# A change to a kernel

A Trainium2 kernel in Tile. Each change is traced through the code before it is run; then its result is given, and at the end why.

## The inputs

From the reference program:

~~~python
D_MODEL = 1024
BATCH = 1
SEQ = 256
DEPTH = 2
HEAD_DIM = 64
MOBA_HEADS = 8
MOBA_BLOCK = 256
MOBA_TOPK = 3
SB_HEADS = 8
MLA_HEADS = 8
MLA_Q_LORA = 256
MLA_KV_LORA = 128
MLA_NOPE = 64
MLA_ROPE = 32
MLA_V = 64
MLA_QK = MLA_NOPE + MLA_ROPE
ROPE_THETA = 500000.0
PARTIAL_ROT = HEAD_DIM // 4
Q_BLOCK = 128
D_FF = 2816
N_BRANCH = 3
BRANCH_W = 512
N_SUB = 3
EPS = 1e-6
MOBA_W = MOBA_HEADS * HEAD_DIM
SB_W = SB_HEADS * HEAD_DIM
SPLIT_1 = 3 * MOBA_W
SPLIT_2 = SPLIT_1 + 3 * SB_W
SPLIT_3 = SPLIT_2 + MLA_Q_LORA
SPLIT_4 = SPLIT_3 + MLA_KV_LORA
SPLIT_5 = SPLIT_4 + MLA_ROPE
N_IN = SPLIT_5 + N_BRANCH * D_MODEL
kernel_name = 'hybrid_moba_stickbreak_mla_macaron'
_drawn_inputs = setup_inputs
def setup_inputs(seed: int = 0) -> dict:
    key = jax.random.key(seed)
    ks = jax.random.split(key, 20)
    f32 = jnp.float32
    nrm = lambda k, shape, fan: jax.random.normal(k, shape, f32) * fan ** -0.5
    return {
        'x': jax.random.normal(ks[0], (BATCH, SEQ, D_MODEL), f32),
        'c': jax.random.normal(ks[1], (BATCH, D_MODEL), f32),
        'ada_w': 0.2 * nrm(ks[2], (DEPTH, D_MODEL, N_SUB * 3 * D_MODEL), D_MODEL),
        'ada_b': 0.01 * jax.random.normal(ks[3], (DEPTH, N_SUB * 3 * D_MODEL), f32),
        'norm_pre': 1.0 + 0.05 * jax.random.normal(ks[4], (DEPTH, N_SUB, D_MODEL), f32),
        'norm_post': 1.0 + 0.05 * jax.random.normal(ks[5], (DEPTH, N_SUB, D_MODEL), f32),
        'ffn_w_gate': nrm(ks[6], (DEPTH, 2, D_MODEL, D_FF), D_MODEL),
        'ffn_w_up': nrm(ks[7], (DEPTH, 2, D_MODEL, D_FF), D_MODEL),
        'ffn_w_down': nrm(ks[8], (DEPTH, 2, D_FF, D_MODEL), D_FF),
        'mix_w_in': nrm(ks[9], (DEPTH, D_MODEL, N_IN), D_MODEL),
        'mix_b_gate': 0.1 * jax.random.normal(ks[10], (DEPTH, N_BRANCH, D_MODEL), f32),
        'mla_q_norm': 1.0 + 0.05 * jax.random.normal(ks[11], (DEPTH, MLA_Q_LORA), f32),
        'mla_w_uq': nrm(ks[12], (DEPTH, MLA_Q_LORA, MLA_HEADS * MLA_QK), MLA_Q_LORA),
        'mla_kv_norm': 1.0 + 0.05 * jax.random.normal(ks[13], (DEPTH, MLA_KV_LORA), f32),
        'mla_w_ukv': nrm(ks[14], (DEPTH, MLA_KV_LORA, MLA_HEADS * (MLA_NOPE + MLA_V)), MLA_KV_LORA),
        'mix_w_branch': nrm(ks[15], (DEPTH, N_BRANCH, BRANCH_W, D_MODEL), BRANCH_W),
        'mix_w_out': nrm(ks[16], (DEPTH, D_MODEL, D_MODEL), D_MODEL),
    }
def setup_inputs(seed=0):
    import zlib
    import numpy as np
    out = dict(_drawn_inputs(seed))
    spreads = {}
    factors = {'mla_q_norm': 4.768}
    for name, (base, spread) in spreads.items():
        noise = np.random.default_rng([zlib.crc32(name.encode()), seed]).standard_normal(out[name].shape)
        drawn = base * np.exp(spread * noise) if base else spread * noise
        out[name] = __import__('jax').numpy.asarray(drawn.astype(out[name].dtype))
    for name, factor in factors.items():
        out[name] = (out[name] * factor).astype(out[name].dtype)
    return out
~~~

## The kernel

This version passes the check below.

~~~python
import math
from contextlib import ExitStack
import numpy as np
import concourse.bass as bass
import concourse.tile as tile
from concourse import mybir
from concourse._compat import with_exitstack
from concourse.masks import make_identity
F32 = mybir.dt.float32
F32R = mybir.dt.float32r
BF = mybir.dt.bfloat16
AF = mybir.ActivationFunctionType
OP = mybir.AluOpType
AX = mybir.AxisListType
D = 1024
S = 256
DFF = 2816
KC = D // 128
EPS = 1e-6
NEG = -1e30
@with_exitstack
def trunk(ctx, tc, x, c, vecs, ada_w, w_gate, w_up, w_down, w_in, w_uq, w_ukv, w_branch, w_out, rope, out):
    nc = tc.nc
    depth = ada_w.shape[0]
    PSUM = bass.MemoryType.PSUM
    const = ctx.enter_context(tc.tile_pool(name="const", bufs=1))
    res = ctx.enter_context(tc.tile_pool(name="res", bufs=1))
    rawp = ctx.enter_context(tc.tile_pool(name="rawp", bufs=2))
    hip = ctx.enter_context(tc.tile_pool(name="hip", bufs=6))
    lop = ctx.enter_context(tc.tile_pool(name="lop", bufs=6))
    adap = ctx.enter_context(tc.tile_pool(name="adap", bufs=2))
    small = ctx.enter_context(tc.tile_pool(name="small", bufs=2))
    psum = ctx.enter_context(tc.tile_pool(name="psum", bufs=1, space=PSUM))
    def ps(cols=S, rows=128, kind="lin"):
        t = psum.tile([128, 512], F32, name=kind, bufs={"lin": 4, "att": 3, "sum": 1}[kind])
        return t[:rows, :cols]
    ident = const.tile([128, 128], F32, name="ident")
    make_identity(nc, ident)
    identb = const.tile([128, 128], BF, name="identb")
    nc.vector.tensor_copy(identb, ident)
    onesn = {}
    for n in (D, 256, 128):
        onesn[n] = const.tile([128, 1], F32, name=f"ones{n}")
        nc.vector.memset(onesn[n], 1.0 / n)
    epst = const.tile([128, 1], F32, name="epst")
    nc.vector.memset(epst, EPS)
    scr_stack = ExitStack()
    scr = scr_stack.enter_context(tc.tile_pool(name="scr", bufs=1))
    zf = scr.tile([128, 128], F32, name="zf")
    nc.gpsimd.memset(zf, 0.0)
    mf = scr.tile([128, 128], F32, name="mf")
    nc.gpsimd.affine_select(out=mf, in_=zf, compare_op=OP.is_ge, fill=NEG, base=0,
                            pattern=[[-1, 128]], channel_multiplier=1)
    mask_qk = const.tile([128, 128], BF, name="mask_qk")
    nc.vector.tensor_copy(mask_qk, mf)
    mf2 = scr.tile([128, 128], F32, name="mf2")
    nc.gpsimd.affine_select(out=mf2, in_=zf, compare_op=OP.is_gt, fill=NEG, base=0,
                            pattern=[[1, 128]], channel_multiplier=-1)
    mask_kq = const.tile([128, 128], BF, name="mask_kq")
    nc.vector.tensor_copy(mask_kq, mf2)
    negones = const.tile([128, 128], F32, name="negones")
    nc.gpsimd.memset(negones, -1.0)
    negtri = const.tile([128, 128], F32, name="negtri")
    nc.gpsimd.affine_select(out=negtri, in_=negones, compare_op=OP.is_ge, fill=0.0, base=0,
                            pattern=[[-1, 128]], channel_multiplier=1)
    def table_after(name, *behind):
        with ExitStack() as es:
            for ins in behind:
                es.enter_context(tc.issue_after(ins.ins))
            nc.scalar.preload_act_table_set(name)
    LOG_EXP = "natural_log_exp_and_others"
    SQRT = "sqrt_and_others"
    nvec = [depth * 24, depth * 72, depth * 24, depth * 24, depth * 2, depth]
    vt = const.tile([128, sum(nvec)], F32, name="vecs")
    gpre, adab, gpost, bgate, qng, kvng = [vt[:, sum(nvec[:i]):sum(nvec[:i + 1])] for i in range(len(nvec))]
    adab = adab.rearrange("p (l n) -> p l n", l=depth)
    ropet = const.tile([128, 4, S], F32, name="ropet")
    xTt = res.tile([128, KC, S], F32, name="xT")
    xT = [xTt[:, k, :] for k in range(KC)]
    cb = const.tile([128, D], F32, name="cb")
    crow = scr.tile([1, D], F32, name="crow")
    one = scr.tile([1, 128], F32, name="one")
    nc.vector.memset(one, 1.0)
    nc.sync.dma_start(crow, c)
    for k in range(0, KC, 2):
        nc.sync.dma_start(xTt[:, k:k + 2, :], x[:, k:k + 2, :])
    nc.sync.dma_start(vt, vecs)
    for i in range(0, D, 512):
        p = ps(512)
        nc.tensor.matmul(p, one, crow[:, i:i + 512], start=True, stop=True)
        silu = nc.scalar.activation(cb[:, i:i + 512], p, AF.Silu)
    table_after(SQRT, silu)
    scr_stack.close()
    modc = const.tile([128, depth, 9, KC], F32, name="modc")
    def ada_dot(raw, l, i, k):
        nc.vector.scalar_tensor_tensor(raw, raw, 1.0, cb, op0=OP.mult, op1=OP.mult, accum_out=modc[:, l, i, k:k + 1])
    ada_todo = [(l, i, k) for l in range(depth) for i in range(9) for k in range(KC)][2 * KC:]
    ada_pos = [0]
    anchor = []
    def ada_until(l, s, part):
        n = min(24 * (3 * l + s) + int(24 * part), len(ada_todo))
        while ada_pos[0] < n:
            al, i, k = ada_todo[ada_pos[0]]
            raw = adap.tile([128, D], F32, name="ada")
            nc.sync.dma_start(raw, ada_w[al, i * D + k * 128:i * D + k * 128 + 128, :])
            with tc.issue_after(anchor[-1].ins):
                ada_dot(raw, al, i, k)
            if k == KC - 1:
                nc.vector.tensor_add(modc[:, al, i, :], modc[:, al, i, :], adab[:, al, i * KC:i * KC + KC])
            ada_pos[0] += 1
    hold = []
    def wsplit(src, kc, ncols, into=None, raws=None):
        step = max(1, min(kc, 1024 // ncols))
        src = src.rearrange("(k p) n -> p k n", p=128)
        if raws is None:
            raw = rawp.tile([128, kc, ncols], F32, name="raw")
            nc.sync.dma_start(raw, src)
            raws = [raw[:, a:min(kc, a + step), :] for a in range(0, kc, step)]
        else:
            for i, raw in enumerate(raws):
                nc.sync.dma_start(raw, src[:, i * step:(i + 1) * step, :])
        parts = []
        for a in range(0, kc, step):
            b = min(kc, a + step)
            if into is None:
                hi = hip.tile([128, b - a, ncols], F32R, name="whi")
                lo = lop.tile([128, b - a, ncols], F32R, name="wlo")
            else:
                hi, lo = [t[:, a:b, :] for t in into]
            with ExitStack() as es:
                for ins in hold:
                    es.enter_context(tc.issue_after(ins.ins))
                nc.scalar.copy(hi, raws[a // step])
                nc.vector.tensor_sub(lo, raws[a // step], hi.bitcast(F32))
            parts.append((hi, lo))
        return lambda i, k, cols=slice(None): parts[k // step][i][:, k % step, cols]
    def mm3(o, whi, wlo, ahi, alo, start, stop):
        nc.tensor.matmul(o, whi, ahi, start=start, stop=False)
        nc.tensor.matmul(o, whi, alo, start=False, stop=False)
        nc.tensor.matmul(o, wlo, ahi, start=False, stop=stop)
    def lin(o, w, wk, cols, act, ak, nk, start, stop):
        for k in range(nk):
            mm3(o, w(0, wk + k, cols), w(1, wk + k, cols), act(0, ak + k), act(1, ak + k),
                start and k == 0, stop and k == nk - 1)
    def mean_of(sqs, n, ahead=False, kind="sum"):
        t = ps(512, kind=kind)
        st = t[:, 0:2]
        for i, sq in enumerate(sqs):
            with tc.high_priority(offset=2000 if ahead and i == len(sqs) - 1 else 0):
                for h in range(2):
                    nc.tensor.matmul(st[:, h:h + 1], sq[:, h * 128:(h + 1) * 128], onesn[n],
                                     start=(i == 0 and h == 0), stop=(i == len(sqs) - 1), skip_group_check=True)
        return t
    def rstd_from(t, ahead=False):
        st = t[:, 0:2]
        with tc.high_priority(offset=2000 if ahead else 0):
            rs = small.tile([128, 2], F32, name="rs")
            ins = nc.scalar.activation(rs, st, AF.Sqrt, bias=epst)
            nc.vector.reciprocal(rs, rs)
            bc = t[:, 256:512]
            for h in range(2):
                nc.tensor.matmul(bc[:, h * 128:(h + 1) * 128], rs[:, h:h + 1].to_broadcast([128, 128]), ident,
                                 start=True, stop=True, skip_group_check=True)
        return bc, ins
    def rstd_of(sqs, n, ahead=False):
        return rstd_from(mean_of(sqs, n, ahead), ahead)
    def sum_sq(acc, src, first):
        if first:
            nc.scalar.activation(acc, src, AF.Square)
        else:
            sq = small.tile([128, S], F32, name="sq")
            nc.scalar.activation(sq, src, AF.Square)
            anchor[:] = [nc.vector.tensor_add(acc, acc, sq)]
    hTt = [res.tile([128, KC, S + 2], F32R, name=f"h{i}") for i in range(2)]
    hT = [[t[:, k, :] for k in range(KC)] for t in hTt]
    hact = lambda i, k: hT[i][k][:, :S]
    yT = res.tile([128, KC, S], F32, name="yT")
    sqp = res.tile([128, S], F32, name="sqp")
    sqx = res.tile([128, S], F32, name="sqx")
    sqm = res.tile([128, S], F32, name="sqm")
    sql = res.tile([128, S], F32, name="sql")
    def scale_col(l, s, acol, ks=slice(0, KC)):
        nc.vector.scalar_tensor_tensor(acol[:, ks], modc[:, l, 3 * s + 1, ks],
                                       1.0, gpre[:, (3 * l + s) * 8:(3 * l + s) * 8 + 8][:, ks], op0=OP.add, op1=OP.mult)
    def modulated(l, s, k, acol, rp):
        hi, lo = [t[k] for t in hT]
        t = small.tile([128, S], F32, name="pn", bufs=4)
        nc.vector.scalar_tensor_tensor(t, xT[k], acol[:, k:k + 1], rp, op0=OP.mult, op1=OP.mult)
        b = modc[:, l, 3 * s, k:k + 1]
        nc.scalar.activation(hi[:, :S], t, AF.Identity, bias=b)
        anchor[:] = [nc.vector.scalar_tensor_tensor(lo[:, :S], t, b, hi[:, :S].bitcast(F32),
                                                    op0=OP.add, op1=OP.subtract)]
    def enter(l, s, res_w, first):
        acol = small.tile([128, KC], F32, name="acol")
        scale_col(l, s, acol)
        ax, ay = small.tile([128, S], F32, name="sq"), sqx
        with tc.high_priority(offset=2000):
            nc.vector.tensor_scalar(ax, xT[0], acol[:, 0:1], None, op0=OP.mult)
            nc.vector.tensor_scalar(ay, yT[:, 0, :], acol[:, 0:1], None, op0=OP.mult)
        rs, _ = rstd_of([sqp, sqm, sql], D, True)
        bb = modc[:, l, 3 * s, :][:, :, None].to_broadcast([128, KC, 2])
        hi, lo = [t[:, :, S:S + 2] for t in hTt]
        nc.vector.tensor_copy(hi, bb)
        nc.vector.tensor_sub(lo, bb, hi.bitcast(F32))
        done = []
        for k in range(KC):
            hi, lo = hT[0][k], hT[1][k]
            with tc.high_priority(offset=2000):
                if k == 0:
                    nc.vector.tensor_mul(ay, ay, rs)
                    head = nc.vector.tensor_add(hi[:, :S], ay, ax)
                with tc.issue_after(head.ins) if k < 2 else ExitStack():
                    nc.vector.tensor_mul(yT[:, k, :], yT[:, k, :], rs)
                nc.vector.tensor_add(xT[k], xT[k], yT[:, k, :])
                if k > 0:
                    hold[:] = [nc.scalar.activation(hi[:, :S], xT[k], AF.Copy, scale=acol[:, k:k + 1])]
                last = nc.vector.scalar_tensor_tensor(lo[:, :S], xT[k], acol[:, k:k + 1], hi[:, :S].bitcast(F32),
                                               op0=OP.mult, op1=OP.subtract)
                sum_sq(sqx, xT[k], k == 0)
            order = [(t, i, j) for i, j in ((0, 0), (1, 0), (0, 1)) for t in first]
            for (p, w, cols), i, j in (order if k < KC - 1 else sorted(order, key=lambda o: first.index(o[0]))):
                done.append(nc.tensor.matmul(p, w(i, k, cols), (hi, lo)[j], start=(k == 0 and i == j == 0),
                                             stop=(k == KC - 1 and j == 1)))
        hold.append(last)
        with tc.high_priority(offset=2000):
            with tc.issue_after(done[96].ins):
                t = mean_of([sqx], D, True)
            bc, _ = rstd_from(t, True)
            rp = small.tile([128, S], F32, name="rpre", bufs=1)
            nc.scalar.copy(rp, bc)
        def finish(ks=slice(0, KC)):
            with tc.high_priority(offset=2000):
                for k in range(KC)[ks]:
                    modulated(l, s, k, acol, bc)
        return rp, finish
    def shift_col(p, scale=1.0):
        b = small.tile([128, 1], F32, name="shift", bufs=8)
        nc.vector.tensor_scalar(b, p[:, S:S + 1], scale, None, op0=OP.mult)
        return b
    def post_col(l, s, res_w):
        g = small.tile([128, KC], F32, name="gcol")
        nc.vector.scalar_tensor_tensor(g, modc[:, l, 3 * s + 2, :], 1.0,
                                       gpost[:, (3 * l + s) * 8:(3 * l + s) * 8 + 8], op0=OP.add, op1=OP.mult)
        if res_w != 1.0:
            nc.vector.tensor_scalar(g, g, res_w, None, op0=OP.mult)
        return g
    def out_tile(n, p, g):
        if n < KC - 1:
            if n < KC - 2:
                sum_sq(sqp, p, n == 0)
            else:
                nc.scalar.activation(sqm, p, AF.Square)
            nc.scalar.activation(yT[:, n, :], p, AF.Copy, scale=g[:, n:n + 1])
        else:
            nc.scalar.activation(sql, p, AF.Square)
            nc.vector.tensor_scalar(yT[:, n, :], p, g[:, n:n + 1], None, op0=OP.mult)
    NF = DFF // 128
    def ffn(l, f, s, res_w, opening=None, ahead=None):
        with ExitStack() as es:
            midp = es.enter_context(tc.tile_pool(name="mid", bufs=1))
            ftmp = es.enter_context(tc.tile_pool(name="ftmp", bufs=2))
            if opening is None:
                wdp = es.enter_context(tc.tile_pool(name="wdp", bufs=1))
            mid = [[midp.tile([128, S], F32R, name=f"mid{i}_{n}") for n in range(NF)] for i in range(2)]
            sg = {}
            last_silu = [None]
            def evac(src, n, p, r=None):
                if src == 0:
                    sg[n] = ftmp.tile([128, S], F32, name="sg", bufs=4) if r is None else yT[:, n, :]
                    if r is None:
                        last_silu[0] = nc.scalar.activation(sg[n], p[:, :S], AF.Silu)
                    else:
                        with tc.high_priority(offset=2000 if n < 3 else 0):
                            nc.vector.tensor_mul(sg[n], p[:, :S], r)
                            b = shift_col(p)
                        nc.scalar.activation(sg[n], sg[n], AF.Silu, bias=b)
                else:
                    m = ftmp.tile([128, S], F32, name="m")
                    if r is None:
                        nc.vector.tensor_mul(m, p[:, :S], sg[n])
                    else:
                        nc.vector.tensor_mul(m, p[:, :S], r)
                        nc.vector.scalar_tensor_tensor(m, m, shift_col(p), sg[n], op0=OP.add, op1=OP.mult)
                    nc.scalar.copy(mid[0][n], m)
                    anchor[:] = [nc.vector.tensor_sub(mid[1][n], m, mid[0][n].bitcast(F32))]
            W = (w_gate[l, f], w_up[l, f])
            ws = {(0, 0): ahead} if ahead else {}
            def weights(src, n):
                g, j = divmod(n - n0, 2)
                if (src, g) not in ws:
                    c0 = (n0 + 2 * g) * 128
                    ws[src, g] = wsplit(W[src][:, c0:min(c0 + 256, DFF)], KC, min(256, DFF - c0))
                return ws[src, g], slice(j * 128, j * 128 + 128)
            n0 = NO if opening else 0
            todo = [(src, n) for g in range(n0, NF, 2) for src in (0, 1) for n in range(g, min(g + 2, NF))]
            if opening is None:
                todo = ([(0, n) for n in range(6)] + [(1, n) for n in range(6)] + todo[12:])
                first = [(ps(S + 2, kind="lin" if i < 4 else "att"),) + weights(*t) for i, t in enumerate(todo[:6])]
                rp, finish = enter(l, s, res_w, first)
                evac(*todo[0], first[0][0], rp)
                finish()
                for i in range(1, 6):
                    evac(*todo[i], first[i][0], rp)
                todo = todo[6:]
            else:
                opening(W, evac)
            for i, (src, n) in enumerate(todo):
                ada_until(l, s, 0.9 * i / len(todo))
                p = ps()
                w, cols = weights(src, n)
                lin(p, w, 0, cols, hact, 0, KC, True, True)
                evac(src, n, p)
            table_after(SQRT, last_silu[0])
            mact = lambda i, k: mid[i][k]
            gc = post_col(l, s, 0.5)
            if opening is not None:
                wdp = es.enter_context(tc.tile_pool(name="wdp", bufs=1))
            for g in range(D // 256):
                pp = [ps(), ps()]
                for k0 in range(0, NF, 8):
                    kc = min(8, NF - k0)
                    w = wsplit(w_down[l, f][k0 * 128:(k0 + kc) * 128, g * 256:(g + 1) * 256], kc, 256,
                               [wdp.tile([128, kc, 256], F32R, name=f"wd{k0}_{i}") for i in range(2)] if g == 3 and k0 else None)
                    for j in range(2):
                        lin(pp[j], w, 0, slice(j * 128, (j + 1) * 128), mact, k0, kc, k0 == 0, k0 + kc == NF)
                for j in range(2):
                    out_tile(2 * g + j, pp[j], gc)
                ada_until(l, s, 1)
    def mixer(l, s, res_w):
        with ExitStack() as es:
            mp = es.enter_context(tc.tile_pool(name="mix", bufs=1))
            at = es.enter_context(tc.tile_pool(name="att", bufs=2))
            R = slice(64, 96)
            swap16 = [(i ^ 16) for i in range(32)]
            swap8 = [(i ^ 8) if i < 16 else i for i in range(32)]
            def win(c0, ncols):
                return wsplit(w_in[l][:, c0:c0 + ncols], KC, ncols)
            def rope_parts(xa, sh, shape, part, tab, mask):
                nc.vector.stream_shuffle(sh, xa, mask)
                C = ropet[part, tab, :]
                Sn = ropet[part, tab + 1, :]
                if len(shape) == 3:
                    C = C[:, None, :].to_broadcast(shape)
                    Sn = Sn[:, None, :].to_broadcast(shape)
                nc.vector.tensor_mul(sh, sh, Sn)
                nc.vector.tensor_mul(xa, xa, C)
            def rope_apply(xa, sh, shape, part, tab, mask):
                rope_parts(xa, sh, shape, part, tab, mask)
                nc.vector.tensor_add(xa, xa, sh)
            def sub_norm(src, nk, gcol, name):
                sq = small.tile([128, S], F32, name="sqs")
                for k in range(nk):
                    sum_sq(sq, src[:, k, :], k == 0)
                t = mean_of([sq], nk * 128, kind="att")
                yield
                rs, ins = rstd_from(t)
                hi = mp.tile([128, nk, S], F32R, name=name + "hi")
                lo = mp.tile([128, nk, S], F32R, name=name + "lo")
                for k in range(nk):
                    nc.vector.scalar_tensor_tensor(src[:, k, :], src[:, k, :], gcol[:, k:k + 1], rs,
                                                   op0=OP.mult, op1=OP.mult)
                    nc.scalar.copy(hi[:, k, :], src[:, k, :])
                    nc.vector.tensor_sub(lo[:, k, :], src[:, k, :], hi[:, k, :].bitcast(F32))
                yield (lambda i, k: (hi, lo)[i][:, k, :]), ins
            cols = [slice(0, 128), slice(128, 256)]
            def chunk_pieces(dst, c0, scale, done=0):
                ws = {}
                def piece(n):
                    if n // 2 not in ws:
                        ws[n // 2] = win(c0 + (n // 2) * 256, 256)
                    p = ps()
                    lin(p, ws[n // 2], 0, cols[n % 2], hact, 0, KC, True, True)
                    nc.scalar.activation(dst[:, n, :], p, AF.Copy, scale=scale)
                return [(2.6, lambda n=n: piece(n)) for n in range(done, 4)]
            def token_pieces(dst, c0):
                ws = {}
                def piece(g, t):
                    if g not in ws:
                        ws[g] = win(c0 + g * 256, 256)
                    w = ws[g]
                    p = ps()
                    ts = cols[t]
                    for k in range(KC):
                        mm3(p, hT[0][k][:, ts], hT[1][k][:, ts], w(0, k), w(1, k), k == 0, k == KC - 1)
                    nc.scalar.copy(dst[:, t, g * 256:(g + 1) * 256], p)
                return [(2.6, lambda g=g, t=t: piece(g, t)) for g in range(2) for t in range(2)]
            def gate_pieces(n, name, box):
                ws = {}
                def piece(m):
                    if m == 0:
                        box["g"] = mp.tile([128, 8, S], F32, name=name)
                    if m // 2 not in ws:
                        ws[m // 2] = win(3488 + n * D + (m // 2) * 256, 256)
                    p = ps()
                    lin(p, ws[m // 2], 0, cols[m % 2], hact, 0, KC, True, True)
                    b = 24 * l + 8 * n + m
                    nc.scalar.activation(box["g"][:, m, :], p, AF.Identity, bias=bgate[:, b:b + 1])
                    if m == KC - 1:
                        box["sig"] = nc.scalar.activation(box["g"], box["g"], AF.Sigmoid)
                        if n != 2:
                            table_after(LOG_EXP, box["sig"])
                return [(2.6, lambda m=m: piece(m)) for m in range(KC)]
            def branch_pieces(n, y, box, done=None):
                ws = {}
                def piece(m):
                    if m // 4 not in ws:
                        ws[m // 4] = wsplit(w_branch[l, n][:, (m // 4) * 512:(m // 4) * 512 + 512], 4, 512)
                    p = ps()
                    lin(p, ws[m // 4], 0, slice((m % 4) * 128, (m % 4) * 128 + 128), y["act"], 0, 4, True, True)
                    nc.vector.tensor_mul(box["g"][:, m, :], p, box["g"][:, m, :])
                    if done is not None:
                        done(m)
                return [(1.3, lambda m=m: piece(m)) for m in range(KC)]
            def weighted(y, po, wT, v, h):
                hd = slice(h * 64, h * 64 + 64)
                nc.tensor.matmul(y[po:po + 64, :], v[:, 0, hd], wT[:, 0:S], start=True, stop=False,
                                 skip_group_check=True)
                nc.tensor.matmul(y[po:po + 64, 128:S], v[:, 1, hd], wT[:, S:S + 128], start=False, stop=True,
                                 skip_group_check=True)
            def softmax_head(q, k):
                sc = ps(384, kind="att")
                nc.tensor.matmul(sc[:, 0:128], q[:, 0:128], k[:, 0:128], start=True, stop=False)
                nc.tensor.matmul(sc[:, 0:128], identb, mask_qk, start=False, stop=True)
                nc.tensor.matmul(sc[:, 128:384], q[:, 128:256], k[:, 0:256], start=True, stop=False,
                                 skip_group_check=True)
                nc.tensor.matmul(sc[:, 256:384], identb, mask_qk, start=False, stop=True, skip_group_check=True)
                nm = at.tile([128, 2], F32, name="nm", bufs=3)
                sm = at.tile([128, 2], F32, name="sm", bufs=3)
                P = at.tile([128, 384], F32, name="P", bufs=3)
                for t, cs in ((0, slice(0, 128)), (1, slice(128, 384))):
                    nc.vector.reduce_max(nm[:, t:t + 1], sc[:, cs], axis=AX.X, negate=True)
                    last_exp[0] = nc.scalar.activation(P[:, cs], sc[:, cs], AF.Exp, bias=nm[:, t:t + 1],
                                                       accum_out=sm[:, t:t + 1])
                r = at.tile([128, 2], F32, name="r", bufs=3)
                nc.vector.reciprocal(r, sm)
                for t, cs in ((0, slice(0, 128)), (1, slice(128, 384))):
                    anchor[:] = [nc.vector.tensor_scalar(P[:, cs], P[:, cs], r[:, t:t + 1], None, op0=OP.mult)]
                yield
                pt = ps(384, kind="att")
                for i in range(3):
                    nc.tensor.transpose(pt[:, i * 128:(i + 1) * 128], P[:, i * 128:(i + 1) * 128], ident)
                wT = at.tile([128, 384], F32, name="wT")
                nc.scalar.copy(wT, pt)
                yield wT
            def stick_head(q, k):
                z = ps(384, kind="att")
                nc.tensor.matmul(z[:, 0:256], k[:, 0:128], q[:, 0:256], start=True, stop=False,
                                 skip_group_check=True)
                nc.tensor.matmul(z[:, 256:384], k[:, 128:256], q[:, 128:256], start=False, stop=False,
                                 skip_group_check=True)
                nc.tensor.matmul(z[:, 0:128], identb, mask_kq, start=False, stop=False, skip_group_check=True)
                nc.tensor.matmul(z[:, 256:384], identb, mask_kq, start=False, stop=False, skip_group_check=True)
                e = at.tile([128, 384], F32, name="P", bufs=3)
                nc.scalar.activation(e, z, AF.Abs)
                nc.scalar.activation(e, e, AF.Exp, scale=-1.0)
                nc.scalar.activation(e, e, AF.Ln, bias=1.0)
                anchor[:] = [nc.vector.scalar_tensor_tensor(e, z, 0.0, e, op0=OP.max, op1=OP.add)]
                yield
                nc.tensor.matmul(z[:, 0:256], negtri, e[:, 0:256], start=False, stop=False, skip_group_check=True)
                nc.tensor.matmul(z[:, 128:256], negones, e[:, 256:384], start=False, stop=False,
                                 skip_group_check=True)
                nc.tensor.matmul(z[:, 256:384], negtri, e[:, 256:384], start=False, stop=True,
                                 skip_group_check=True)
                wT = at.tile([128, 384], F32, name="wT")
                nc.scalar.activation(wT, z, AF.Exp)
                yield wT
            last_exp = [None]
            def attend(fn, q, k, v, box, fill, lag):
                hi = mp.tile([128, 4, S], F32R, name="ybhi", bufs=2)
                lo = mp.tile([128, 4, S], F32R, name="yblo", bufs=2)
                box["act"] = lambda i, k: (hi, lo)[i][:, k, :]
                gens, wts, ys = {}, {}, {}
                NS = 9 + lag
                done, spent, total = 0, 0.0, sum(w for w, _ in fill)
                for t in range(NS):
                    h = t - lag - 1
                    if h >= 0:
                        if h % 2 == 0:
                            ys[h // 2] = ps(S, kind="sum")
                        y = ys[h // 2]
                        weighted(y, 64 * (h % 2), wts.pop(h), v, h)
                        if h % 2:
                            nc.scalar.copy(hi[:, h // 2, :], y)
                            nc.vector.tensor_sub(lo[:, h // 2, :], y, hi[:, h // 2, :].bitcast(F32))
                    if 0 <= t - lag < 8:
                        wts[t - lag] = next(gens.pop(t - lag))
                    if t < 8:
                        gens[t] = fn(q(t), k(t))
                        next(gens[t])
                    while done < len(fill) and (spent < total * (t + 1) / NS or t == NS - 1):
                        spent += fill[done][0]
                        fill[done][1]()
                        done += 1
                        progress()
            steps = [0]
            def progress():
                steps[0] += 1
                if steps[0] % 2 == 0:
                    ada_until(l, s, min(1.0, max(0, steps[0] - 14) / 54))
            wb = [win(1536 + 256 * i, 256) for i in range(3)]
            first = [(ps(S + 2, kind="lin" if i < 4 else "att"), wb[i // 2], cols[i % 2]) for i in range(6)]
            rp, finish = enter(l, s, res_w, first)
            qkb = mp.tile([128, 8, S], F32, name="km")
            vb = mp.tile([128, 2, 512], F32, name="vm")
            qka = mp.tile([128, 8, S], F32, name="qk")
            va = mp.tile([128, 2, 512], F32, name="v")
            def evac_first(i):
                p, dst, scale = first[i][0], qkb[:, i, :], 0.125 if i < 4 else 1.0
                with tc.high_priority(offset=2000 if i < 2 else 0):
                    nc.vector.tensor_mul(dst, p[:, :S], rp)
                    nc.scalar.activation(dst, dst, AF.Identity, bias=shift_col(p, scale), scale=scale)
            evac_first(0)
            finish(slice(0, 4))
            evac_first(1)
            finish(slice(4, 8))
            for i in range(2, 6):
                evac_first(i)
            for _, piece in chunk_pieces(qkb[:, 4:8], 2048, 1.0, 2):
                piece()
            cq, ckv, kr = yT[:, 0:2, :], yT[:, 2:3, :], yT[:, 3, :]
            wq, wk = win(3072, 256), win(3328, 160)
            for w, cs, dst in ((wq, cols[0], cq[:, 0, :]), (wq, cols[1], cq[:, 1, :]), (wk, cols[0], ckv[:, 0, :]),
                               (wk, slice(64, 160), kr[:96])):
                p = ps(S, dst.shape[0])
                lin(p, w, 0, cs, hact, 0, KC, True, True)
                nc.scalar.copy(dst, p)
            norms = []
            for i, (_, piece) in enumerate(token_pieces(vb, 2560)):
                piece()
                if i == 1:
                    norms = [sub_norm(cq, 2, qng[:, 2 * l:2 * l + 2], "cqn"),
                             sub_norm(ckv, 1, kvng[:, l:l + 1], "ckn")]
                    for n in norms:
                        next(n)
            (cqn, i0), (ckn, i1) = [next(n) for n in norms]
            table_after(LOG_EXP, i0, i1)
            krs = mp.tile([128, 4, S], F32, name="sh")[R, 0, :]
            rope_apply(kr[R], krs, [32, S], R, 2, swap16)
            krot = mp.tile([128, S], F32, name="krot")
            nc.vector.tensor_copy(krot[R], kr[R])
            def rope_half(qk, a):
                sh = mp.tile([128, 4, S], F32, name="sh")
                rope_apply(qk[:, 4 * a:4 * a + 4, :], sh, [128, 4, S], slice(0, 128), 0, swap8)
            qm, km, vm = yT, qkb, vb
            def up_pieces():
                ws = {}
                def w_of(name):
                    if name not in ws:
                        ws[name] = wsplit(w_uq[l], 2, 768) if name == "q" else wsplit(w_ukv[l], 1, 1024)
                    return ws[name]
                def q_up(h):
                    p = ps()
                    lin(p, w_of("q"), 0, slice(64 * h, 64 * h + 128), cqn, 0, 2, True, True)
                    for j in range(2):
                        nc.scalar.activation(qm[:64, h + j, :], p[64 * j:64 * j + 64], AF.Copy, scale=96 ** -0.5)
                def q_rot(a):
                    p = ps()
                    lin(p, w_of("q"), 0, slice(512 + 128 * a, 640 + 128 * a), cqn, 0, 2, True, True)
                    nc.scalar.activation(rot[:, a, :], p, AF.Copy, scale=96 ** -0.5)
                    if a == 1:
                        sh = mp.tile([128, 4, S], F32, name="sh")[:, 0:2, :]
                        rope_parts(rot, sh, [128, 2, S], slice(0, 128), 2, swap16)
                        for j in range(4):
                            part = slice(32 * j, 32 * j + 32)
                            nc.vector.tensor_add(qm[R].rearrange("p (a j) s -> p a j s", j=4)[:, :, j, :],
                                                 rot[part], sh[part])
                def k_up(h):
                    if h == 0:
                        nc.vector.tensor_copy(km[R], krot[R][:, None, :].to_broadcast([32, 8, S]))
                    p = ps()
                    lin(p, w_of("k"), 0, slice(64 * h, 64 * h + 128), ckn, 0, 1, True, True)
                    for j in range(2):
                        nc.scalar.copy(km[:64, h + j, :], p[64 * j:64 * j + 64])
                def v_up(t):
                    w = w_of("k")
                    vv = [w(i, 0, slice(512, 1024)) for i in range(2)]
                    p = ps(512)
                    mm3(p, ckn(0, 0)[:, cols[t]], ckn(1, 0)[:, cols[t]], vv[0], vv[1], True, True)
                    nc.scalar.copy(vm[:, t, :], p)
                rot = mp.tile([128, 2, S], F32, name="rot")
                return ([(0.65, lambda a=a: q_rot(a)) for a in range(2)]
                        + [(0.65, lambda h=h: q_up(h)) for h in range(0, 8, 2)]
                        + [(0.33, lambda h=h: k_up(h)) for h in range(0, 8, 2)]
                        + [(0.65, lambda t=t: v_up(t)) for t in range(2)])
            def of64(qk, c0):
                return lambda h: qk[64 * (h % 2):64 * (h % 2) + 64, c0 + h // 2, :]
            ga, gb, gc = {}, {}, {}
            yc, ya, yb = {}, {}, {}
            qa_p = chunk_pieces(qka[:, 0:4], 0, 0.125)
            ka_p = chunk_pieces(qka[:, 4:8], 512, 1.0)
            ropes = [(0, lambda a=a: rope_half(qka, a)) for a in range(2)]
            attend(stick_head, of64(qkb, 0), of64(qkb, 4), vb, yb,
                   qa_p + ka_p + ropes[:1] + token_pieces(va, 1024) + ropes[1:], 1)
            def add_a(m):
                nc.vector.tensor_add(gb["g"][:, m, :], gb["g"][:, m, :], ga["g"][:, m, :])
            attend(softmax_head, of64(qka, 0), of64(qka, 4), va, ya,
                   up_pieces() + gate_pieces(1, "ga", gb) + branch_pieces(1, yb, gb), 2)
            attend(softmax_head, lambda h: qm[:96, h, :], lambda h: km[:96, h, :], vm, yc,
                   gate_pieces(0, "gb", ga) + branch_pieces(0, ya, ga, add_a) + gate_pieces(2, "gb", gc), 2)
            table_after(SQRT, last_exp[0], gc["sig"])
            def add_c(m):
                g = gc["g"][:, m, :]
                nc.vector.tensor_add(g, g, gb["g"][:, m, :])
                nc.scalar.copy(hT[0][m][:, :S], g)
                nc.vector.tensor_sub(hT[1][m][:, :S], g, hT[0][m][:, :S].bitcast(F32))
            for _, piece in branch_pieces(2, yc, gc, add_c):
                piece()
            ada_until(l, s, 1)
            gcol = post_col(l, s, 1.0)
            for g in range(4):
                if g == 2:
                    ahead = wsplit(w_gate[l, 1][:, :256], KC, 256, raws=[mp.tile([128, 4, 256], F32, name=n) for n in ("v", "vm")])
                w = wsplit(w_out[l][:, g * 256:(g + 1) * 256], KC, 256,
                           [mp.tile([128, KC, 256], F32R, name=n) for n in (("ga", "gb"), ("km", "qk"))[g - 2]]
                           if g > 1 else None)
                pp = [ps(), ps()]
                for k0, nk in ((0, KC - 1), (KC - 1, 1)) if g == 0 else ((0, KC),):
                    for j in range(2):
                        lin(pp[j], w, k0, cols[j], hact, k0, nk, k0 == 0, k0 + nk == KC)
                for j in range(2):
                    out_tile(2 * g + j, pp[j], gcol)
                ada_until(l, s, 1)
        return ahead
    NO = 6
    def open_ada(k, pool):
        raw = pool.tile([128, 2, D], F32, name="oada", bufs=3)
        nc.sync.dma_start(raw, ada_w[0].rearrange("(i k p) n -> p k i n", p=128, k=KC)[:, k, 0:2, :])
        for i in range(2):
            ada_dot(raw[:, i, :], 0, i, k)
        nc.vector.tensor_add(modc[:, 0, 0:2, k], modc[:, 0, 0:2, k],
                             adab[:, 0].rearrange("p (i k) -> p i k", k=KC)[:, 0:2, k])
    def opening(W, evac):
        with tc.tile_pool(name="open", bufs=2) as op:
            with tc.high_priority(offset=2000):
                for k in range(0, KC, 2):
                    sq = yT[:, k:k + 2, :]
                    if k < 4:
                        nc.vector.tensor_mul(sq, xTt[:, k:k + 2, :], xTt[:, k:k + 2, :])
                    else:
                        nc.scalar.activation(sq, xTt[:, k:k + 2, :], AF.Square)
                    if k > 0:
                        nc.vector.tensor_add(yT[:, 0:2, :], yT[:, 0:2, :], sq)
                nc.vector.tensor_add(yT[:, 0, :], yT[:, 0, :], yT[:, 1, :])
                bc, _ = rstd_of([yT[:, 0, :]], D)
                rp = small.tile([128, S], F32, name="rpre", bufs=1)
                nc.scalar.copy(rp, bc)
            acol = small.tile([128, KC], F32, name="acol")
            banks = [ps(512, kind="lin" if j < 4 else "att") for j in range(NO)]
            def load(k):
                raw = rawp.tile([128, 2, NO * 128], F32, name="raw")
                for a in range(2):
                    nc.sync.dma_start(raw[:, a, :], W[a][k * 128:(k + 1) * 128, :NO * 128])
                parts = []
                for a in range(2):
                    hi = hip.tile([128, NO * 128], F32R, name="whi")
                    lo = lop.tile([128, NO * 128], F32R, name="wlo")
                    nc.scalar.copy(hi, raw[:, a, :])
                    nc.vector.tensor_sub(lo, raw[:, a, :], hi.bitcast(F32))
                    parts.append((hi, lo))
                return parts
            open_ada(0, op)
            parts = load(0)
            for k in range(KC):
                if k + 1 < KC:
                    ahead = load(k + 1)
                    open_ada(k + 1, op)
                with tc.high_priority(offset=2000 if k == 0 else 0):
                    scale_col(0, 0, acol, slice(k, k + 1))
                    modulated(0, 0, k, acol, rp)
                for j in range(NO):
                    for a in range(2):
                        o = banks[j][:, a * 256:(a + 1) * 256]
                        whi, wlo = [t[:, j * 128:(j + 1) * 128] for t in parts[a]]
                        last = k == KC - 1 and a == 1
                        for i, (wt, act) in enumerate(((whi, 0), (whi, 1), (wlo, 0))):
                            nc.tensor.matmul(o, wt, hact(act, k), start=(k == 0 and a == 0 and i == 0),
                                             stop=(last and i == 2), skip_group_check=True)
                parts = ahead
        nc.sync.dma_start(ropet, rope.rearrange("r p s -> p r s"))
        for j in range(NO):
            evac(0, j, banks[j][:, :256])
            evac(1, j, banks[j][:, 256:])
    for l in range(depth):
        ffn(l, 0, 0, 0.5, opening if l == 0 else None)
        ahead = mixer(l, 1, 0.5)
        ffn(l, 1, 2, 1.0, ahead=ahead)
    rs, _ = rstd_of([sqp, sqm, sql], D)
    for k in range(0, KC, 2):
        for j in range(k, k + 2):
            nc.vector.tensor_mul(yT[:, j, :], yT[:, j, :], rs)
            nc.vector.tensor_add(xT[j], xT[j], yT[:, j, :])
        nc.sync.dma_start(out[:, k:k + 2, :], xTt[:, k:k + 2, :])
def _rope_tables():
    def table(n_rot):
        inv = np.power(np.float32(500000.0), -np.arange(0, n_rot, 2, dtype=np.float32) / np.float32(n_rot))
        ang = np.arange(S, dtype=np.float32)[:, None] * inv[None, :].astype(np.float32)
        return np.cos(ang).T.astype(np.float32), np.sin(ang).T.astype(np.float32)
    r = np.zeros((4, 128, S), np.float32)
    r[0] = 1.0
    c, s = table(16)
    for h in (0, 64):
        r[0, h:h + 8] = c
        r[0, h + 8:h + 16] = c
        r[1, h:h + 8] = -s
        r[1, h + 8:h + 16] = s
    c, s = table(32)
    for h in range(0, 128, 32):
        r[2, h:h + 16] = c
        r[2, h + 16:h + 32] = c
        r[3, h:h + 16] = -s
        r[3, h + 16:h + 32] = s
    return r
def _layout(inp):
    def columns(a):
        return np.asarray(a).reshape(-1, 128)
    depth = inp['ada_w'].shape[0]
    x = np.asarray(inp['x']).reshape(S, KC, 128).transpose(2, 1, 0)
    vecs = np.concatenate([columns(inp[n]) for n in ('norm_pre', 'ada_b', 'norm_post', 'mix_b_gate',
                                                     'mla_q_norm', 'mla_kv_norm')]).T
    uq = np.asarray(inp['mla_w_uq']).reshape(depth, 256, 8, 96)
    ukv = np.asarray(inp['mla_w_ukv']).reshape(depth, 128, 8, 128)
    def parts(w):
        return np.concatenate([w[..., :64].reshape(depth, w.shape[1], -1), w[..., 64:].reshape(depth, w.shape[1], -1)],
                              axis=2)
    arrays = {'x': x, 'c': inp['c'], 'vecs': vecs, 'ada_w': np.asarray(inp['ada_w']).transpose(0, 2, 1)}
    for n in ('ffn_w_gate', 'ffn_w_up', 'ffn_w_down', 'mix_w_in'):
        arrays[n] = inp[n]
    arrays['mla_w_uq'], arrays['mla_w_ukv'] = parts(uq), parts(ukv)
    for n in ('mix_w_branch', 'mix_w_out'):
        arrays[n] = inp[n]
    arrays['rope'] = _rope_tables()
    return {n: np.ascontiguousarray(a) for n, a in arrays.items()}
def kernel(**inputs):
    import concourse.bacc as _bacc
    from concourse.bass_utils import run_bass_kernel_spmd as _run
    nc = _bacc.Bacc("TRN2", target_bir_lowering=False, num_devices=1)
    arrays, args = {}, []
    for name, a in _layout(inputs).items():
        arrays[f"in_{name}_dram"] = a
        args.append(nc.dram_tensor(f"in_{name}_dram", a.shape, mybir.dt.from_np(a.dtype), kind="ExternalInput").ap())
    args.append(nc.dram_tensor("out_0_dram", (128, KC, S), F32, kind="ExternalOutput").ap())
    with tile.TileContext(nc) as tc:
        trunk(tc, *args)
    r = _run(nc, [arrays], core_ids=[0])
    return np.ascontiguousarray(r.results[0]["out_0_dram"].transpose(2, 1, 0)).reshape(1, S, D)
~~~

## The check

Each version is built for the chip and then run in the instruction-level simulator with its race detector on. The run must end, and the outputs must be finite and agree with the reference within bounds. A version can fail by a data race, a semaphore race, a deadlock, NaN or inf, wrong values, a read of memory that it has not written, or a refusal by the build. The simulator fills memory that was never written with NaN and refuses most reads of bytes that still belong to an earlier tile. Tile gives a tile its slot at its first write; tiles of one tag take their slots in the order in which the code first writes them, while other ready work may be reordered; a deadlock over slots is found when the kernel is built. The race detector takes semaphore waits and drains, with what follows from them, as order. Queue order serves between TensorE's matmuls and transposes, except in the row-tile case below; on another engine it does not order a compute instruction's write after an earlier compute instruction's read, whatever the distance. It also counts as data races, when nothing orders them, two engines on one PSUM bank and 32-partition quadrant, reads included; two matmuls from different row tiles of one tiling mode into one bank and quadrant; and two Pool instructions in which different Q7 cores both read or both write the same 16 partitions, the cores being counted from each operand's start partition. A wait on an engine's compute instruction covers its earlier compute instructions. Most reads of SBUF or PSUM bytes last written under another tensor's name are refused, padding included.

## Change 1, to the kernel above

~~~diff
--- before.py
+++ after.py
@@ -93,7 +93,7 @@
     scr_stack.close()
     modc = const.tile([128, depth, 9, KC], F32, name="modc")
     def ada_dot(raw, l, i, k):
-        nc.vector.scalar_tensor_tensor(raw, raw, 1.0, cb, op0=OP.mult, op1=OP.mult, accum_out=modc[:, l, i, k:k + 1])
+        return nc.vector.scalar_tensor_tensor(raw, raw, 1.0, cb, op0=OP.mult, op1=OP.mult, accum_out=modc[:, l, i, k:k + 1])
     ada_todo = [(l, i, k) for l in range(depth) for i in range(9) for k in range(KC)][2 * KC:]
     ada_pos = [0]
     anchor = []
@@ -180,7 +180,7 @@
     sqm = res.tile([128, S], F32, name="sqm")
     sql = res.tile([128, S], F32, name="sql")
     def scale_col(l, s, acol, ks=slice(0, KC)):
-        nc.vector.scalar_tensor_tensor(acol[:, ks], modc[:, l, 3 * s + 1, ks],
+        return nc.vector.scalar_tensor_tensor(acol[:, ks], modc[:, l, 3 * s + 1, ks],
                                        1.0, gpre[:, (3 * l + s) * 8:(3 * l + s) * 8 + 8][:, ks], op0=OP.add, op1=OP.mult)
     def modulated(l, s, k, acol, rp):
         hi, lo = [t[k] for t in hT]
@@ -622,13 +622,6 @@
                 ada_until(l, s, 1)
         return ahead
     NO = 6
-    def open_ada(k, pool):
-        raw = pool.tile([128, 2, D], F32, name="oada", bufs=3)
-        nc.sync.dma_start(raw, ada_w[0].rearrange("(i k p) n -> p k i n", p=128, k=KC)[:, k, 0:2, :])
-        for i in range(2):
-            ada_dot(raw[:, i, :], 0, i, k)
-        nc.vector.tensor_add(modc[:, 0, 0:2, k], modc[:, 0, 0:2, k],
-                             adab[:, 0].rearrange("p (i k) -> p i k", k=KC)[:, 0:2, k])
     def opening(W, evac):
         with tc.tile_pool(name="open", bufs=2) as op:
             with tc.high_priority(offset=2000):
@@ -646,36 +639,62 @@
                 nc.scalar.copy(rp, bc)
             acol = small.tile([128, KC], F32, name="acol")
             banks = [ps(512, kind="lin" if j < 4 else "att") for j in range(NO)]
+            bias = adab[:, 0].rearrange("p (i k) -> p i k", k=KC)
             def load(k):
+                rows = slice(k * 128, (k + 1) * 128)
+                ada = [None, None]
+                for i in (1, 0):
+                    ada[i] = op.tile([128, D], F32, name=f"oada{i}", bufs=2)
+                    nc.sync.dma_start(ada[i], ada_w[0, i * D + k * 128:i * D + k * 128 + 128, :])
                 raw = rawp.tile([128, 2, NO * 128], F32, name="raw")
                 for a in range(2):
-                    nc.sync.dma_start(raw[:, a, :], W[a][k * 128:(k + 1) * 128, :NO * 128])
-                parts = []
-                for a in range(2):
-                    hi = hip.tile([128, NO * 128], F32R, name="whi")
-                    lo = lop.tile([128, NO * 128], F32R, name="wlo")
-                    nc.scalar.copy(hi, raw[:, a, :])
-                    nc.vector.tensor_sub(lo, raw[:, a, :], hi.bitcast(F32))
-                    parts.append((hi, lo))
-                return parts
-            open_ada(0, op)
-            parts = load(0)
+                    nc.sync.dma_start(raw[:, a, :], W[a][rows, :NO * 128])
+                return ada, raw
+            chain = []
+            def queue(fn, *args, **kw):
+                with tc.issue_after(chain[-1].ins) if chain else ExitStack():
+                    chain.append(fn(*args, **kw))
+            def split(raw, a):
+                hi = hip.tile([128, NO * 128], F32R, name="whi")
+                lo = lop.tile([128, NO * 128], F32R, name="wlo")
+                nc.scalar.copy(hi, raw[:, a, :])
+                queue(nc.vector.tensor_sub, lo, raw[:, a, :], hi.bitcast(F32))
+                return hi, lo
+            def low_part(k):
+                queue(nc.vector.scalar_tensor_tensor, hT[1][k][:, :S], pn[k], modc[:, 0, 0, k:k + 1],
+                      hT[0][k][:, :S].bitcast(F32), op0=OP.add, op1=OP.subtract)
+            loaded = [load(k) for k in range(2)]
+            pn = []
             for k in range(KC):
-                if k + 1 < KC:
-                    ahead = load(k + 1)
-                    open_ada(k + 1, op)
-                with tc.high_priority(offset=2000 if k == 0 else 0):
-                    scale_col(0, 0, acol, slice(k, k + 1))
-                    modulated(0, 0, k, acol, rp)
-                for j in range(NO):
-                    for a in range(2):
-                        o = banks[j][:, a * 256:(a + 1) * 256]
-                        whi, wlo = [t[:, j * 128:(j + 1) * 128] for t in parts[a]]
-                        last = k == KC - 1 and a == 1
-                        for i, (wt, act) in enumerate(((whi, 0), (whi, 1), (wlo, 0))):
-                            nc.tensor.matmul(o, wt, hact(act, k), start=(k == 0 and a == 0 and i == 0),
-                                             stop=(last and i == 2), skip_group_check=True)
-                parts = ahead
+                if 0 < k < KC - 1:
+                    loaded.append(load(k + 1))
+                ada, raw = loaded[k]
+                for i in (1, 0):
+                    queue(ada_dot, ada[i], 0, i, k)
+                if k > 0:
+                    low_part(k - 1)
+                queue(nc.vector.tensor_add, modc[:, 0, 0:2, k], modc[:, 0, 0:2, k], bias[:, 0:2, k])
+                if k > 0:
+                    parts = [split(raw, 0)]
+                queue(scale_col, 0, 0, acol, slice(k, k + 1))
+                if k > 0:
+                    parts.append(split(raw, 1))
+                pn.append(small.tile([128, S], F32, name="pn", bufs=4))
+                queue(nc.vector.scalar_tensor_tensor, pn[k], xT[k], acol[:, k:k + 1], rp, op0=OP.mult, op1=OP.mult)
+                hi, lo = [t[k][:, :S] for t in hT]
+                nc.scalar.activation(hi, pn[k], AF.Identity, bias=modc[:, 0, 0, k:k + 1])
+                if k == 0:
+                    parts = [split(raw, a) for a in range(2)]
+                if k == KC - 1:
+                    low_part(k)
+                ops = [(i, j, a) for i in range(3) for j in range(NO) for a in range(2)]
+                if k == KC - 1:
+                    ops.sort(key=lambda o: o[1:])
+                for i, j, a in ops:
+                    nc.tensor.matmul(banks[j][:, a * 256:(a + 1) * 256], parts[a][i == 1][:, j * 128:(j + 1) * 128],
+                                     (hi, hi, lo)[i], start=(k == 0 and a == 0 and i == 0),
+                                     stop=(k == KC - 1 and a == 1 and i == 2), skip_group_check=True)
+            anchor[:] = chain[-1:]
         nc.sync.dma_start(ropet, rope.rearrange("r p s -> p r s"))
         for j in range(NO):
             evac(0, j, banks[j][:, :256])
~~~

### Trace

1. The hunks in order.
 - `ada_dot` and `scale_col` gain a `return`; operands unchanged.
 - `open_ada` goes, with its tag `oada` (3 slots of [128, 2, 1024]).
 - `load(k)` now issues only DMAs, into `oada1`, `oada0` (2 slots each of [128, 1024]) and `raw`, and returns `ada, raw`.
 - `queue` chains VectorE instructions with `issue_after`; `split` makes one `whi`/`wlo` pair; `low_part(k)` writes `hT[1][k][:, :S]`.
 - The k loop is rewritten: `modulated` is replaced by inline instructions on `pn`, `hi` and a later `low_part`; matmul order becomes `ops`; `anchor` is set at the end.

2. Returns. `queue` appends `fn(...)` and later uses `chain[-1].ins`. Each queued callable must return its instruction: `ada_dot` and `scale_col` now do, and the others are `nc.vector` calls whose results the passing code already uses with `.ins` through `anchor[:] = [nc.vector.tensor_add(...)]`. Closed.

3. Space. The old `oada` held 3 × 8 KiB = 24 KiB per partition. The new pair holds 2 × 4 + 2 × 4 = 16 KiB. The `raw`, `whi`, `wlo` and `pn` shapes are those already used, `pn` with 4 slots. The pool shrinks, so no overflow arises here.

4. Slots of `oada0`, `oada1` and `raw`. `loaded = [load(k) for k in range(2)]` fills both slots. At k = 1, `loaded.append(load(2))` takes slot 0 again; its readers, the two `ada_dot` calls and `split(raw, a)` of k = 0, are already traced. At k = 4, load(5) follows the readers of load(3). At k = 6, load(7) is the last; at k = 7 nothing is loaded. Trips 0 to 7 all have an entry in `loaded`. No slot cycle is visible.

5. Coefficients. `ada_dot` for i = 1 and 0 writes `modc[:, 0, i, k]` through the accumulator output; the tensor_add then adds `bias[:, 0:2, k]`; `scale_col` reads `modc[:, 0, 1, k]` after that and writes `acol[:, k]`. At k = 1, `low_part(0)` sits between the dots and the add, but it reads `modc[:, 0, 0, 0:1]`, finished in trip 0. The indices agree with the removed `open_ada`. `rp` and `xT` have earlier writers. Values sound.

6. Weight parts. At k = 0 `parts` is made by `[split(raw, a) for a in range(2)]`; for k > 0 by the two `split` calls around `scale_col`. Both precede the trip's matmuls. `parts[a][i == 1]` gives whi, wlo, whi for i = 0, 1, 2, paired with `(hi, hi, lo)[i]`: whi·hi, wlo·hi, whi·lo. That is the right set of products. Six slots of `whi` cover three trips, each trip taking two.

7. PSUM flags. At k = 0 the order is i, then j, then a. The first matmul in bank j is (0, j, 0) with start set; (0, j, 1) finds its columns' bits clear and overwrites, as the Trainium skill's PSUM page states for a group after `first_mm` in one bank. Trip 7 sorts by (j, a, i), so the stop matmul (a = 1, i = 2) is last in each bank. Six banks, 4 `lin` and 2 `att`, as before.

8. Chain against other engines: can it lock? Trip 0 queues dot, dot, add, scale, pn product, and two subtractions. The subtractions need `hi` copies by ScalarE, which need only `raw`. `low_part(0)` in trip 1 needs the trip 0 activation, which needs `pn[0]`. Each edge points to earlier-traced work. `pn` slots: `pn[4]` reuses the slot of `pn[0]`, whose last reader `low_part(0)` was traced in trip 1. No cycle appears.

9. Who writes the low part before each matmul reads it? The lines are
 `hi, lo = [t[k][:, :S] for t in hT]`, then the matmul operand `(hi, hi, lo)[i]` for `ops = [(i, j, a) for i in range(3) ...]`.
 Every trip therefore includes i = 2, which reads `hT[1][k][:, :S]`. The writers are
 `if k > 0: low_part(k - 1)` and `if k == KC - 1: low_part(k)`.

10. Trip 0 by hand: `k > 0` is false, and 0 is not 7, so no `low_part` is traced. The 36 matmuls follow, 12 of them with i = 2 on `hT[1][0][:, :256]`. `low_part(0)` is traced only in trip 1, after those matmuls. Trip 3: `low_part(2)` is traced, then matmuls read `hT[1][3]`; its writer comes in trip 4. Trip 7: `low_part(6)` and then `low_part(7)` are traced before the matmuls, so only this last trip reads a written low part.

11. Could another instruction have written these bytes under the name `h1`? `hTt` is allocated in `res`; the writers of `hTt[1]` are `enter`, `modulated`, `add_c` and now `low_part`. `opening` runs first, for l = 0, inside `ffn(0, 0, ...)` with `opening` given, so `enter` is skipped. `modulated` is no longer called in `opening`. No memset touches `hTt`. So at trip 0 the whole tile `h1` has no writer at all; at trip 3 columns of chunk 3 have none.

12. Could reordering by the scheduler save it? Dependencies are taken from traced accesses: the matmul precedes `low_part(0)`, so the write must follow the read as a WAR edge. The order is fixed the wrong way round, and `issue_after` only adds order on VectorE. The read stays ahead of its write. This also confirms step 8: the WAR edge leaves no cycle, since the matmuls need only `parts` and `hi`.

13. Weighing. In seven of eight trips the i = 2 matmuls read low-part bytes that nothing has written, on every schedule. The tile `h1` even gets its slot only at a write that is traced later. What is met first is a read of unwritten memory in trip 0; NaN in the six banks would be a consequence of it. The forecast is a failure on that read, with NaN as the nearest alternative report. Slots, chain, flags and values elsewhere stand.

Verdict before the run: it reads memory that it has not written, or goes out of bounds (chance of passing: 3 in 100).

### Result

The version read memory that it had not written, or went out of bounds.

~~~text
RuntimeError: Attempt to read data for sbuf tensor h1_138 (id: 27) accessed memory that's uninitialized
~~~

## Trying a fix

Steps 9 and 10 found this fault. `h1_138` is `hTt[1]`, name `h1`; in trip 0 its chunk 0 is read by the 12 matmuls with i = 2 before `low_part(0)`. A repair must trace those products behind their writer, keeping the delayed `low_part`.

~~~diff
--- before.py
+++ after.py
@@ -674,4 +674,8 @@
                 if k > 0:
                     low_part(k - 1)
+                    for j in range(NO):
+                        for a in range(2):
+                            nc.tensor.matmul(banks[j][:, a * 256:(a + 1) * 256], parts[a][0][:, j * 128:(j + 1) * 128],
+                                             lo, start=False, stop=False, skip_group_check=True)
                 queue(nc.vector.tensor_add, modc[:, 0, 0:2, k], modc[:, 0, 0:2, k], bias[:, 0:2, k])
                 if k > 0:
@@ -688,5 +692,5 @@
                 if k == KC - 1:
                     low_part(k)
-                ops = [(i, j, a) for i in range(3) for j in range(NO) for a in range(2)]
+                ops = [(i, j, a) for i in range(3 if k == KC - 1 else 2) for j in range(NO) for a in range(2)]
                 if k == KC - 1:
                     ops.sort(key=lambda o: o[1:])
~~~

Each `low_part(k - 1)` now precedes its 12 products, which use `parts` and `lo` of the earlier trip before either is rebound. Trip 7 keeps all three products. Every half bank still gets 24 matmuls, with start first and stop last. The six `whi` slots suffice, since trip k reuses those of k - 3, whose readers are traced by then. The remaining risk is a fault in the VectorE chain that the unwritten read hid; it weighs little. Chance of passing: 88 in 100.

The patched version passed the check.

The run confirms the cause and the cure (not run on a chip). The patch adds only the order that the product needs: in trips 0 to 6 it moves the i = 2 matmuls one trip later, and the delayed `low_part` stays. No other place needs mending. The forecast's "Every half bank" with "start first and stop last" is false: start falls only in the a = 0 half, stop only in the a = 1 half. No hunk was tested alone.

## Why change 1 failed

The check refuses most reads of unwritten memory, this matmul's read of `h1` among them, and Tile orders conflicting accesses as the code traces them. Before the change `modulated(0, 0, k, acol, rp)` wrote both `hi` and `lo` ahead of trip k's matmuls.

A chip would be harmed (not run): by the code, seven chunks would multiply `whi` with leftover SBUF bytes in place of the low part.

The trace in hindsight. The forecast was right. Steps 9 to 11 decided it. The counts hold: 36 matmuls in trip 0, 12 of them on the low part, seven bad trips of eight. Step 12's "the matmuls need only `parts` and `hi`" is false: `(hi, hi, lo)[i]` makes 12 of trip 0's 36 read `lo`, and all write `banks`; no `lo` writer is traced before them, so the conclusion stands. The result settles step 13's doubt between an unwritten read and NaN. The patched version's pass bears out steps 4 and 8 on slots and chain, with `low_part` still delayed. The failing run does not show when `h1` got its slot, only that the build finished and the run reached the read.

To carry over. When a change delays the write of one operand part to the next loop trip, check by hand in the first, a middle and the last trip that every read of that part is still traced after its write.
